# A change to a kernel

A Trainium2 kernel in Tile for eight cores. Each change is traced through the code before it is run; then its result is given, and at the end why.

## The inputs

From the reference program:

~~~python
D_MODEL = 1024
BATCH = 1
SEQ = 128
DEPTH = 2
DEC_BATCH = 1
DEC_SEQ = 512
PAST_LEN = 128
GRID_W = 64
HEAD_DIM = 64
N_HEADS = 8
N_KV_HEADS = 2
ATTN_WIDTH = N_HEADS * HEAD_DIM
KV_WIDTH = N_KV_HEADS * HEAD_DIM
POOL_WIDTH = D_MODEL - ATTN_WIDTH
POOL_WINDOWS = (2, 4, 8, 16)
N_POOL_GROUPS = 4
POOL_GROUP_DIM = POOL_WIDTH // N_POOL_GROUPS
IN_WIDTH = ATTN_WIDTH + 2 * KV_WIDTH + POOL_WIDTH
D_FF = 2816
CONV_WIDTH = 3
Q_BLOCK = 128
ROPE_THETA = 10000.0
EPS = 1e-6
N_MOD = 6
kernel_name = 'hybrid_attn_pool_diffusion_trunk'
_drawn_inputs = setup_float32
def setup_float32(seed: int = 0) -> dict:
    key = jax.random.key(0)
    ks = jax.random.split(key, 24)
    nrm = jax.random.normal
    f32 = jnp.float32
    d = D_MODEL
    return {
        'x_prompt': nrm(ks[0], (BATCH, SEQ, d), f32),
        'x_sample': nrm(ks[1], (DEC_BATCH, DEC_SEQ, d), f32),
        'cache_k': nrm(ks[2], (DEC_BATCH, DEPTH, PAST_LEN, N_KV_HEADS, HEAD_DIM), f32),
        'cache_v': nrm(ks[3], (DEC_BATCH, DEPTH, PAST_LEN, N_KV_HEADS, HEAD_DIM), f32),
        'c': nrm(ks[4], (DEC_BATCH, d), f32),
        'c_ctx': nrm(ks[5], (d,), f32),
        'w_mod': nrm(ks[6], (DEPTH, d, N_MOD * d), f32) * (0.5 * d ** -0.5),
        'b_mod': nrm(ks[7], (DEPTH, N_MOD * d), f32) * 0.01,
        'norm1_g': 1.0 + 0.05 * nrm(ks[8], (DEPTH, d), f32),
        'w_in': nrm(ks[9], (DEPTH, d, IN_WIDTH), f32) * d ** -0.5,
        'q_norm_g': 1.0 + 0.05 * nrm(ks[10], (DEPTH, HEAD_DIM), f32),
        'k_norm_g': 1.0 + 0.05 * nrm(ks[11], (DEPTH, HEAD_DIM), f32),
        'w_pool': nrm(ks[12], (DEPTH, N_POOL_GROUPS, POOL_GROUP_DIM, POOL_GROUP_DIM), f32) * POOL_GROUP_DIM ** -0.5,
        'pool_scale': 1.0 + 0.05 * nrm(ks[13], (DEPTH, POOL_WIDTH), f32),
        'w_out': nrm(ks[14], (DEPTH, d, d), f32) * d ** -0.5,
        'norm2_g': 1.0 + 0.05 * nrm(ks[15], (DEPTH, d), f32),
        'w_up': nrm(ks[16], (DEPTH, d, 2 * D_FF), f32) * d ** -0.5,
        'conv_w': nrm(ks[17], (DEPTH, CONV_WIDTH, 2 * D_FF), f32) * CONV_WIDTH ** -0.5,
        'conv_b': nrm(ks[18], (DEPTH, 2 * D_FF), f32) * 0.01,
        'w_down': nrm(ks[19], (DEPTH, D_FF, d), f32) * D_FF ** -0.5,
        'final_norm_g': 1.0 + 0.05 * nrm(ks[20], (d,), f32),
    }
def setup_float32(seed=0):
    import zlib
    import numpy as np
    out = dict(_drawn_inputs(seed))
    spreads = {}
    factors = {'cache_k': 8.0,
     'cache_v': 6.665,
     'b_mod': 3.696,
     'q_norm_g': 8.0,
     'pool_scale': 3.926,
     'conv_b': 8.0}
    for name, (base, spread) in spreads.items():
        noise = np.random.default_rng([zlib.crc32(name.encode()), seed]).standard_normal(out[name].shape)
        drawn = base * np.exp(spread * noise) if base else spread * noise
        out[name] = __import__('jax').numpy.asarray(drawn.astype(out[name].dtype))
    for name, factor in factors.items():
        out[name] = (out[name] * factor).astype(out[name].dtype)
    return out
def setup_inputs():
    return {k: jnp.asarray(v).astype(jnp.bfloat16) for k, v in setup_float32(0).items()}
~~~

## The kernel

This version passes the check below.

~~~python
import numpy as np
from concourse import mybir
import concourse.bass as bass
BF = mybir.dt.bfloat16
F32 = mybir.dt.float32
HF = mybir.dt.float16
AF = mybir.ActivationFunctionType
OP = mybir.AluOpType
AX = mybir.AxisListType
PSUM = bass.MemoryType.PSUM
EPS = 1e-6
NT = 640
CH = [(0, 256, 0), (256, 256, 0), (512, 128, 1)]
GROUPS = [list(range(8))]
MW = [128, 128, 96]
def input_shard_spec():
    eight = ("core_a", "core_b", "hbm")
    return {
        "x_sample": (None, None, eight),
        "x_prompt": (None, None, eight),
        "c": (None, eight),
        "c_ctx": (eight,),
        "w_mod": (None, eight, None),
        "norm1_g": (None, eight),
        "norm2_g": (None, eight),
        "final_norm_g": (eight,),
        "w_out": (None, None, eight),
        "w_down": (None, eight, None),
        "cache_k": (None, None, None, "core_a", None),
        "cache_v": (None, None, None, "core_a", None),
    }
def _tables():
    import ml_dtypes
    bf = ml_dtypes.bfloat16
    ident = np.eye(128, dtype=np.float32)
    blk = np.zeros((128, 128), np.float32)
    blk[:64, :64] = 1.0 / 64
    blk[64:, 64:] = 1.0 / 64
    perm = np.zeros((128, 128), np.float32)
    for m in range(128):
        if (m % 32) < 16:
            perm[m + 16, m] = -1.0
        else:
            perm[m - 16, m] = 1.0
    t = np.arange(512)
    inv = (10000.0 ** (-np.arange(16, dtype=np.float32) / 16)).astype(np.float32)
    pos = np.stack([(t // 64), (t % 64)]).astype(np.float32)
    ang = np.zeros((128, 512), np.float32)
    for p in range(128):
        d = p % 64
        ang[p] = pos[d // 32] * inv[d % 16]
    cos, sin = np.cos(ang), np.sin(ang)
    pb = np.zeros((4, 128, 6, 128), np.float32)
    def band(w, L):
        m = np.zeros((L, L), np.float32)
        for q in range(L):
            lo, hi = max(q - w // 2, 0), min(q + (w - w // 2), L)
            m[lo:hi, q] = 1.0 / (hi - lo)
            m[q, q] -= 1.0
        return m
    for gi, w in enumerate((2, 4, 8, 16)):
        m = band(w, 512)
        pb[gi, :, 0] = m[0:128, 0:128]
        pb[gi, :, 1] = m[128:256, 128:256]
        pb[gi, :, 2] = m[384:512, 384:512]
        pb[gi, :, 3] = m[0:128, 128:256]
        pb[gi, :, 4] = m[256:384, 128:256]
        pb[gi, :, 5] = band(w, 128)
    small = np.concatenate([ident, blk, perm], axis=1)
    trig = np.concatenate([cos, sin], axis=1)
    return small.astype(bf), trig.astype(np.float16), pb.reshape(512, 768).astype(np.float16)
class _InOrder:
    def __init__(self, tc, engine):
        self._tc, self._engine = tc, engine
    def __getattr__(self, name):
        call = getattr(self._engine, name)
        def run(*args, **kw):
            return self._tc.keep_in_program_order(call(*args, **kw))
        return run
def kernel(tc, ins, outs):
    nc = tc.nc
    V, S, T = (_InOrder(tc, e) for e in (nc.vector, nc.scalar, nc.tensor))
    G, SP = _InOrder(tc, nc.gpsimd), nc.sync
    small_np, trig_np, pool_np = _tables()
    d_small = nc.inline_tensor(small_np, name="tab_small")
    d_trig = nc.inline_tensor(trig_np, name="tab_trig")
    d_pool = nc.inline_tensor(pool_np, name="tab_pool")
    pid = SP.partition_id()
    kvh = pid // 4
    pgrp = pid // 2
    import contextlib
    es = contextlib.ExitStack()
    with es:
        cp = es.enter_context(tc.tile_pool(name="const", bufs=1))
        wp = es.enter_context(tc.tile_pool(name="work", bufs=2))
        pm = es.enter_context(tc.tile_pool(name="pm", bufs=4, space=PSUM))
        ps2 = es.enter_context(tc.tile_pool(name="ps2", bufs=2, space=PSUM))
        def ct(shape, dt, name, tag=None):
            return cp.tile(shape, dt, name=name, tag=tag or name)
        def table(name):
            S.preload_act_table_set(name)
        def tab(inst):
            return inst
        def scoped(label):
            def deco(fn):
                def run(*a):
                    tag = "_".join(str(v) for v in a if isinstance(v, int))
                    with nc.named_scope(f"{label}_{tag}"):
                        return fn(*a)
                return run
            return deco
        chain = {"after": None, "prev": [], "depth": 2}
        sync = mybir.DependencyInfo(mybir.DependencyClass.Sync, mybir.DependencyReason.DATA)
        def load(out, in_):
            d = SP.dma_start(out=out, in_=in_)
            if chain["after"] is not None:
                tc.add_manual_dep(d.ins, chain["after"].ins.name, sync, reason="later load")
                depth = chain["depth"]
                if len(chain["prev"]) >= depth:
                    tc.add_manual_dep(d.ins, chain["prev"][-depth].ins.name, sync, reason="few loads in flight")
                chain["prev"].append(d)
        crow = ct([2, 128], BF, "crow")
        SP.dma_start(out=crow[0:1, :], in_=ins["c"][:, :])
        SP.dma_start(out=crow[1:2, :], in_=ins["c_ctx"].rearrange("(o f) -> o f", o=1))
        tbl = ct([128, 384], BF, "tbl")
        SP.dma_start(out=tbl[:], in_=d_small[:, :])
        ident, blk, perm = tbl[:, 0:128], tbl[:, 128:256], tbl[:, 256:384]
        xown = ct([128, 5, 128], BF, "xown")
        SP.dma_start(out=xown[:, 0:4, :], in_=ins["x_sample"][0].rearrange("(j p) f -> p j f", p=128))
        SP.dma_start(out=xown[:, 4, :], in_=ins["x_prompt"][0])
        wmod = [ct([128, 6144], BF, "wmod0", "wmod"), None]
        def load_wmod(l, j0, j1):
            load(out=wmod[l][:, j0 * 1024:j1 * 1024], in_=ins["w_mod"][l][:, j0 * 1024:j1 * 1024])
        load_wmod(0, 0, 1)
        load_wmod(0, 1, 2)
        ov = ct([19, 128], BF, "ov")
        G.dma_start(out=ov[12:14, :], in_=ins["norm1_g"][:, :])
        SP.dma_start(out=ov[0:12, :], in_=ins["b_mod"].rearrange("l (j f) -> (l j) f", f=1024)[:, bass.ds(pid * 128, 128)])
        G.dma_start(out=ov[14:16, :], in_=ins["norm2_g"][:, :])
        G.dma_start(out=ov[16:17, :], in_=ins["final_norm_g"].rearrange("(o f) -> o f", o=1))
        G.dma_start(out=ov[17:19, 0:64], in_=ins["q_norm_g"][:, :])
        G.dma_start(out=ov[17:19, 64:128], in_=ins["k_norm_g"][:, :])
        win = [ct([128, 8, 512], BF, "win0")]
        wup = [ct([128, 8, 704], BF, "wup0")]
        wdn = [ct([128, 3, 1024], BF, "wdn0")]
        weff = [ct([128, 8, 128], HF, f"weff{l}") for l in range(2)]
        wo2 = [ct([128, 4, 128], BF, "wo20", "wo2")]
        wo1 = [ct([128, 8, 128], BF, "wo10", "wo1")]
        wpl = [ct([128, 4, 128], BF, "wpl0", "wpl")]
        crk_t = ct([128, 2, 64], BF, "crk")
        vuc_t = ct([128, 2, 128], BF, "vuc")
        kgb_t = ct([128, 2, 64], BF, "kgb")
        crk = [crk_t[:, l, :] for l in range(2)]
        vuc = [vuc_t[:, l, :] for l in range(2)]
        kgb = [kgb_t[:, l, :] for l in range(2)]
        cv = ct([8, 704], BF, "cv")
        psr = ct([8, 128], BF, "psr")
        def load_qk(l):
            w = ins["w_in"][l].rearrange("(k p) f -> p k f", p=128)
            load(out=win[l][:, :, 0:64], in_=w[:, :, bass.ds(pid * 64, 64)])
            load(out=win[l][:, :, 64:128], in_=w[:, :, bass.ds(kvh * 64 + 512, 64)])
        def load_vu(l):
            w = ins["w_in"][l].rearrange("(k p) f -> p k f", p=128)
            load(out=win[l][:, :, 128:192], in_=w[:, :, bass.ds(kvh * 64 + 640, 64)])
            load(out=win[l][:, :, 192:256], in_=w[:, :, bass.ds(pid * 64 + 768, 64)])
        def load_kv_all(l):
            w = ins["w_in"][l].rearrange("(k p) f -> p k f", p=128)
            load(out=win[l][:, :, 256:512], in_=w[:, :, 512:768])
        def load_out(l):
            w = ins["w_out"][l]
            load(out=wo1[l][64:128, :, :], in_=w[0:512, :].rearrange("(r c) n -> c r n", c=64))
            load(out=wo2[l][:], in_=w[512:1024, :].rearrange("(g d) n -> d g n", d=128))
            load(out=wpl[l][:], in_=ins["w_pool"][l].rearrange("g c d -> c g d"))
        def load_ffn(l):
            w = ins["w_up"][l].rearrange("(k p) f -> p k f", p=128)
            load(out=wup[l][:, :, 0:352], in_=w[:, :, bass.ds(pid * 352, 352)])
            load(out=wup[l][:, :, 352:704], in_=w[:, :, bass.ds(pid * 352 + 2816, 352)])
            load(out=wdn[l][:, 0:2, :], in_=ins["w_down"][l, 0:256, :].rearrange("(k p) f -> p k f", p=128))
            load(out=wdn[l][0:96, 2, :], in_=ins["w_down"][l, 256:352, :])
        trig = ct([128, 1024], HF, "trig")
        ptab = ct([128, 6, 128], HF, "ptab")
        load_qk(0)
        for h in range(2):
            SP.dma_start(out=cv[0:6, h * 352:h * 352 + 352], in_=ins["conv_w"].rearrange("l c f -> (l c) f")[:, bass.ds(pid * 352 + h * 2816, 352)])
            SP.dma_start(out=cv[6:8, h * 352:h * 352 + 352], in_=ins["conv_b"][:, bass.ds(pid * 352 + h * 2816, 352)])
        def load_rest(l):
            load_kv_all(l)
        eps_t = ct([128, 1], F32, "eps_t")
        V.memset(eps_t[:], EPS)
        lnb = ct([128, 1], F32, "lnb")
        V.memset(lnb[:], 0.0)
        V.memset(lnb[0:64, :], float(np.log(0.125)))
        ones_c = ct([128, 1], BF, "ones_c")
        V.memset(ones_c[:], 1.0)
        ones8 = ct([8, 128], F32, "ones8")
        V.memset(ones8[:], 1.0)
        X = ct([128, NT], F32, "X")
        kT = [ct([65, 640], HF, f"kT{l}") for l in range(2)]
        kTp = [ct([65, 128], HF, f"kTp{l}") for l in range(2)]
        qT = [ct([65, NT], HF, f"qT{l}") for l in range(2)]
        vu = [ct([128, 5, 192], HF, f"vu{l}") for l in range(2)]
        nmp = ct([128, 5, 65], HF, "nmp")
        Z = [ct([128, 514], HF, f"Z{m}") for m in range(6)]
        Zp = [ct([128, 130], HF, f"Zp{m}") for m in range(6)]
        def init_rest():
            V.memset(nmp[:], 0.0)
            for m in range(6):
                V.memset(Z[m][:, 0:514:513], 0.0)
                V.memset(Zp[m][:, 0:130:129], 0.0)
            for l in range(2):
                V.memset(kT[l][64:65, :], 1.0)
                V.memset(kTp[l][64:65, :], 1.0)
                V.memset(vu[l][:, :, 0:64], 1.0)
                V.memset(vuc_t[:, l, 0:64], 1.0)
        def per_chunk(fn):
            return [fn(ci, c) for ci, c in enumerate(CH)]
        mod_r = [ct([128, 8, 4], F32, "modr0"), ct([128, 8, 8], F32, "modr1"), ct([128, 8, 12], F32, "modr2")]
        mix_r = [per_chunk(lambda ci, c: ct([128, 8, c[1]], HF, f"mixr_{ci}"))] * 2
        ag2_r = [per_chunk(lambda ci, c: ct([128, 8, c[1]], HF, f"ag2r_{ci}"))] * 2
        ag2_q = [per_chunk(lambda ci, c: ct([8, c[1]], F32, f"ag2q_{ci}"))] * 2
        dn_r = [per_chunk(lambda ci, c: ct([128, 8, c[1]], HF, f"dnr_{ci}"))] * 2
        ag1_q = per_chunk(lambda ci, c: ct([8, c[1]], F32, f"ag1q_{ci}"))
        fin_b = per_chunk(lambda ci, c: ct([128, 4 * (c[1] // 128) * 130], F32, f"finr_{ci}"))
        ag1_r = [fin_b[ci][:, 0:4 * W].bitcast(HF).rearrange("p (r w) -> p r w", r=8) for ci, (t0, W, s) in enumerate(CH)]
        fin_r = [fin_b[ci][:].rearrange("p (r w) -> p r w", r=8) for ci, (t0, W, s) in enumerate(CH)]
        shared = [t[:] for t in mod_r]
        for grp in (mix_r[0], ag2_r[0], ag2_q[0], dn_r[0], ag1_q, fin_b):
            shared += [t[:] for t in grp]
        cc = es.enter_context(tc.collective(replica_groups=GROUPS, shared_outs=shared, sems=42))
        sems = iter(cc.sems)
        def ag(dst, src):
            sem = next(sems)
            inc = cc.remote_dma_broadcast_einops(dst[:], src, remote_sem=sem, repeat="R p f -> S p R f")
            cc.wait_inc(sem, inc, acquire=[dst[:]])
        def ag_row(dst, src):
            sem = next(sems)
            inc = cc.remote_dma_broadcast_einops(dst[:], src, remote_sem=sem, repeat="R p f -> S (R p) f")
            cc.wait_inc(sem, inc, acquire=[dst[:]])
        def a2a(dst, src):
            sem = next(sems)
            inc = cc.remote_dma_broadcast_einops(dst[:], src, remote_sem=sem, rearrange="R p S f -> S p R f")
            cc.wait_inc(sem, inc, acquire=[dst[:]])
        def mm(out, lhsT, rhs, k, n):
            return T.matmul(out, lhsT, rhs, start=(k == 0), stop=(k == n - 1))
        def bank(name="acc"):
            return pm.tile([128, 512], F32, name=name, tag="acc")
        csil = ct([2, 128], HF, "csil")
        table("silu_and_others")
        tab(S.activation(csil[:], crow[:], AF.Silu))
        table("natural_log_exp_and_others")
        p = bank()
        mm(p[:, 0:2], csil[:], ident[0:2, 0:2], 0, 1)
        sT = ct([128, 2], HF, "sT")
        V.tensor_copy(sT[:], p[:, 0:2])
        ovT = ct([128, 19], F32, "ovT")
        m = [ct([128, 6, 2], F32, f"m{l}") for l in range(2)]
        @scoped('mod_send')
        def mod_send(l, j0, j1, i):
            n = j1 - j0
            pj = bank()
            for r in range(8):
                for j in range(n):
                    c = (r * n + j) * 2
                    o = (j0 + j) * 1024 + r * 128
                    mm(pj[:, c:c + 2], wmod[l][:, o:o + 128], sT[:], 0, 1)
            ms = wp.tile([128, 8, 12], F32, name="ms", tag="ms")
            V.tensor_copy(ms[:, :, 0:2 * n], pj[:, 0:16 * n].rearrange("p (r f) -> p r f", r=8))
            a2a(mod_r[i], ms[:, :, 0:2 * n])
        @scoped('mod_recv')
        def mod_recv(l, j0, j1, i):
            n = j1 - j0
            red = wp.tile([128, 12], F32, name="red", tag="red")
            V.tensor_reduce(red[:, 0:2 * n], mod_r[i][:].rearrange("p r f -> p f r"), AX.X, OP.add)
            V.tensor_tensor(
                m[l][:, j0:j1, :],
                red[:, 0:2 * n].rearrange("p (j s) -> p j s", s=2),
                ovT[:, 6 * l + j0:6 * l + j1].unsqueeze(2).to_broadcast([128, n, 2]),
                OP.add,
            )
        G1 = [ct([128, 2], F32, f"G1{l}") for l in range(2)]
        G2 = [ct([128, 2], F32, f"G2{l}") for l in range(2)]
        def prep_ov():
            p = bank()
            mm(p[:, 0:19], ov[:], ident[0:19, 0:19], 0, 1)
            V.tensor_copy(ovT[:], p[:, 0:19])
        cw = ct([128, 6, 8], F32, "cw")
        cosg = [ct([128, 512], HF, f"cosg{l}") for l in range(2)]
        permg = [ct([128, 128], HF, f"permg{l}") for l in range(2)]
        pscT = ct([128, 8], F32, "pscT")
        @scoped('prep_att')
        def prep_att(l):
            V.tensor_scalar(cosg[l][:], trig[:, 0:512], ovT[:, 17 + l:18 + l], None, OP.mult)
            V.tensor_scalar(permg[l][:], perm, ovT[:, 17 + l:18 + l], None, OP.mult)
            p = bank()
            mm(p[0:64, 0:128], crk[l], ident, 0, 1)
            V.tensor_copy(kT[l][0:64, 0:128], p[0:64, 0:128])
        wplT = [None, None]
        wos = [None, None]
        @scoped('prep_pool')
        def prep_pool(l):
            if l == 0:
                p = bank()
                mm(p[:, 0:8], psr[:], ident[0:8, 0:8], 0, 1)
                V.tensor_copy(pscT[:], p[:, 0:8])
            G.tensor_copy(weff[l][64:128, :, :], wo1[l][64:128, :, :])
            wos[l] = wp.tile([128, 4, 128], HF, name="wos", tag="wos", bufs=1)
            for g in range(4):
                G.tensor_scalar(wos[l][:, g, :], wo2[l][:, g, :], pscT[:, 4 * l + g:4 * l + g + 1], None, OP.mult)
        def prep_out(l):
            p = bank()
            for g in range(4):
                mm(p[:, g * 128:(g + 1) * 128], wpl[l][:, g, :], ident, 0, 1)
            wplT[l] = wp.tile([128, 4, 128], HF, name="wplT", tag="wplT", bufs=1)
            S.activation(wplT[l][:].rearrange("p g d -> p (g d)"), p[:], AF.Copy)
            yield
            for hh in range(2):
                p = bank()
                for r in range(4 * hh, 4 * hh + 4):
                    g, half = r // 2, r % 2
                    mm(p[0:64, (r % 4) * 128:(r % 4 + 1) * 128], wplT[l][:, g, half * 64:half * 64 + 64], wos[l][:, g, :], 0, 1)
                dst = weff[l][0:64, 4 * hh:4 * hh + 4, :].rearrange("p r n -> p (r n)")
                if hh == l:
                    S.activation(dst, p[0:64, :], AF.Copy)
                else:
                    V.tensor_copy(dst, p[0:64, :])
            yield
        def mcol(mt):
            return (mt // 3) * 352 + (mt % 3) * 128
        @scoped('prep_cw')
        def prep_cw():
            for mt in range(6):
                w = MW[mt % 3]
                p = bank()
                mm(p[0:w, 0:8], cv[:, mcol(mt):mcol(mt) + w], ident[0:8, 0:8], 0, 1)
                V.tensor_copy(cw[0:w, mt, :], p[0:w, 0:8])
        class Stage:
            def __init__(self, label, gen):
                self.label, self.gen = label, gen
            def __call__(self, n=1):
                out = None
                for _ in range(n):
                    with nc.named_scope(self.label):
                        out = next(self.gen)
                return out
            def rest(self):
                with nc.named_scope(self.label):
                    for _ in self.gen:
                        pass
        def stage(label):
            def deco(fn):
                def make(*a):
                    tag = "_".join(str(v) for v in a if isinstance(v, int))
                    return Stage(f"{label}_{tag}", fn(*a))
                return make
            return deco
        PREP_OUT = stage('prep_out')(prep_out)
        def warm(n):
            p = bank("warm")
            for _ in range(n):
                T.matmul(p[:], ident, trig[:, 0:512], start=True, stop=True)
        @stage('P')
        def P(l, ci, h):
            t0, W, s = CH[ci]
            def vu_tile(j):
                jt = t0 // 128 + j
                p = bank("pvu")
                for k in range(8):
                    mm(p[:, 0:128], h[:, k, j * 128:(j + 1) * 128], win[l][:, k, 128:256], k, 8)
                if s:
                    V.tensor_copy(vu[l][:, jt, 64:192], p[:, 0:128])
                else:
                    S.activation(vu[l][:, jt, 64:192], p[:, 0:128], AF.Copy)
            p = bank("pqk")
            for k in range(8):
                mm(p[:, 0:W], win[l][:, k, 0:128], h[:, k, :], k, 8)
            y = wp.tile([128, W], HF, name="y", tag=f"y{W}")
            if s:
                V.tensor_copy(y[:], p[:, 0:W])
            else:
                S.activation(y[:], p[:, 0:W], AF.Copy)
            sq = wp.tile([128, W], BF, name="sq", tag=f"sq{W}")
            V.tensor_tensor(sq[:], y[:], y[:], OP.mult)
            yield
            vu_tile(0)
            yield
            pms = bank("pms")
            mm(pms[:, 0:W], blk, sq[:], 0, 1)
            ln = wp.tile([128, W], F32, name="ln", tag=f"ln{W}")
            rs = wp.tile([128, W], HF, name="rs", tag=f"rs{W}")
            S.activation(ln[:], pms[:, 0:W], AF.Ln, bias=eps_t[:])
            S.activation(rs[:], ln[:], AF.Exp, bias=lnb[:], scale=-0.5)
            t1 = wp.tile([128, W], HF, name="t1", tag=f"t1{W}")
            if s == 0:
                prot = bank("prot")
                mm(prot[:, 0:W], permg[l][:], y[:], 0, 1)
                t2 = wp.tile([128, W], HF, name="t2", tag=f"t2{W}")
                V.tensor_tensor(t1[:], y[:], cosg[l][:, t0:t0 + W], OP.mult)
                V.tensor_tensor(t2[:], prot[:, 0:W], trig[:, 512 + t0:512 + t0 + W], OP.mult)
                V.tensor_tensor(t1[:], t1[:], t2[:], OP.add)
                kd = kT[l][0:64, 128 + t0:128 + t0 + W]
            else:
                V.tensor_scalar(t1[:], y[:], ovT[:, 17 + l:18 + l], None, OP.mult)
                kd = kTp[l][0:64, 0:W]
            V.tensor_tensor(kd, t1[64:128, :], rs[64:128, :], OP.mult)
            V.tensor_tensor(qT[l][0:64, t0:t0 + W], t1[0:64, :], rs[0:64, :], OP.mult)
            yield
            if s == 0:
                vu_tile(1)
                yield
            else:
                p = bank("pkv")
                for k in range(8):
                    mm(p[:, 0:256], h[:, k, :], win[l][:, k, 256:512], k, 8)
                kv = wp.tile([128, 256], F32, name="kv", tag="kv", bufs=1)
                S.activation(kv[:], p[:, 0:256], AF.Copy)
                yield
                kvo = wp.tile([128, 256], BF, name="kvo", tag="kvo", bufs=1)
                ksq = wp.tile([128, 128], F32, name="ksq", tag="ksq", bufs=1)
                kss = wp.tile([128, 2], F32, name="kss", tag="kss")
                for hh in range(2):
                    S.activation(ksq[:, hh * 64:hh * 64 + 64], kv[:, hh * 64:hh * 64 + 64], AF.Square, accum_out=kss[:, hh:hh + 1])
                S.activation(kss[:], kss[:], AF.Ln, bias=eps_t[:], scale=1.0 / 64)
                S.activation(kss[:], kss[:], AF.Exp, scale=-0.5)
                G.tensor_copy(kvo[:, 128:256], kv[:, 128:256])
                for hh in range(2):
                    V.scalar_tensor_tensor(kvo[:, hh * 64:hh * 64 + 64], kv[:, hh * 64:hh * 64 + 64], kss[:, hh:hh + 1], kgb[l], OP.mult, OP.mult)
                SP.dma_start(out=outs[2][0, l].rearrange("t h d -> t (h d)"), in_=kvo[:, 0:128])
                SP.dma_start(out=outs[3][0, l].rearrange("t h d -> t (h d)"), in_=kvo[:, 128:256])
                yield
        @stage('ATT')
        def ATT(l, ci):
            t0, W, s = CH[ci]
            nq = W // 128
            nk = 640 if s == 0 else 128
            nkt = nk // 128
            keys = kT[l] if s == 0 else kTp[l]
            for j in range(nq):
                jt = t0 // 128 + j
                sc = ps2.tile([128, 640], F32, name="sc", tag="wide")
                q = qT[l][0:64, jt * 128:(jt + 1) * 128]
                T.matmul(sc[:, 0:min(nk, 512)], q, keys[0:64, 0:min(nk, 512)], start=True, stop=True)
                if nk > 512:
                    T.matmul(sc[:, 512:640], q, keys[0:64, 512:640], start=True, stop=True)
                V.tensor_reduce(nmp[:, jt, 64:65], sc[:, 0:nk], AX.X, OP.max, negate=True)
                yield
            pn = bank("pn")
            for j in range(nq):
                jt = t0 // 128 + j
                T.matmul(pn[0:65, j * 128:(j + 1) * 128], nmp[:, jt, :], ident, start=True, stop=True)
            if ci == 1:
                V.tensor_copy(qT[l][64:65, t0:t0 + W], pn[64:65, 0:W])
            else:
                S.activation(qT[l][64:65, t0:t0 + W], pn[64:65, 0:W], AF.Copy)
            yield
            PT = wp.tile([128, nkt, W], HF, name="PT", tag=f"PT{s}", bufs=2 - s)
            qa = qT[l][0:65, t0:t0 + W]
            for j0 in range(0, nkt, 2):
                n = min(2, nkt - j0)
                p = bank("pst")
                for j in range(j0, j0 + n):
                    T.matmul(p[:, (j - j0) * W:(j - j0 + 1) * W], keys[0:65, j * 128:(j + 1) * 128], qa, start=True, stop=True)
                S.activation(PT[:, j0:j0 + n, :], p[:, 0:n * W].rearrange("p (j w) -> p j w", w=W), AF.Exp)
                yield
            po = bank("po")
            for j in range(nkt):
                if s == 0:
                    vv = vuc[l][:, 0:128] if j == 0 else vu[l][:, j - 1, 0:128]
                else:
                    vv = vu[l][:, 4, 0:128]
                mm(po[:, 0:W], vv, PT[:, j, :], j, nkt)
            ln = wp.tile([128, W], F32, name="aln", tag=f"ln{W}")
            rec = wp.tile([128, W], F32, name="rec", tag=f"rec{W}")
            S.activation(ln[64:128, :], po[0:64, 0:W], AF.Ln)
            S.activation(rec[64:128, :], ln[64:128, :], AF.Exp, scale=-1.0)
            V.tensor_tensor(msgs[ci][64:128, :], po[64:128, 0:W], rec[64:128, :], OP.mult)
            ag(mix_r[l][ci], msgs[ci][:])
            yield
        msgs = [ct([128, W], HF, f"msg{ci}") for ci, (t0, W, s) in enumerate(CH)]
        @stage('POOL')
        def POOL(l, ci):
            t0, W, s = CH[ci]
            pp = bank("pp")
            for j in range(W // 128):
                jt = t0 // 128 + j
                if s:
                    srcs = [(4, 5)]
                else:
                    srcs = [(jt, 0 if jt == 0 else 2 if jt == 3 else 1)]
                    if jt > 0:
                        srcs.append((jt - 1, 3))
                    if jt < 3:
                        srcs.append((jt + 1, 4))
                for i, (sj, b) in enumerate(srcs):
                    mm(pp[0:64, j * 128:(j + 1) * 128], vu[l][:, sj, 128:192], ptab[:, b, :], i, len(srcs))
            if s:
                V.tensor_copy(msgs[ci][0:64, :], pp[0:64, 0:W])
            else:
                S.activation(msgs[ci][0:64, :], pp[0:64, 0:W], AF.Copy)
            yield
        @stage('SQ')
        def SQ(ci, dstq):
            t0, W, s = CH[ci]
            xq = wp.tile([128, W], BF, name="xq", tag=f"xq{W}")
            S.activation(xq[:], X[:, t0:t0 + W], AF.Square)
            yield
            pq = bank("pq")
            mm(pq[0:1, 0:W], ones_c[:], xq[:], 0, 1)
            qr = wp.tile([1, W], F32, name="qr", tag=f"qr{W}")
            last = S.activation(qr[:], pq[0:1, 0:W], AF.Copy)
            ag_row(dstq, qr[:])
            yield last
        @stage('H')
        def H(ci, Gs, sh, dst, dstq):
            t0, W, s = CH[ci]
            pr = bank("pr")
            mm(pr[:, 0:W], ones8[:], dstq[:], 0, 1)
            ln = wp.tile([128, W], F32, name="rln", tag=f"ln{W}")
            rb = wp.tile([128, W], F32, name="rb", tag=f"rec{W}")
            S.activation(ln[:], pr[:, 0:W], AF.Ln, bias=eps_t[:], scale=1.0 / 1024)
            S.activation(rb[:], ln[:], AF.Exp, scale=-0.5)
            yield
            xs = wp.tile([128, W], F32, name="xs", tag=f"xs{W}")
            V.scalar_tensor_tensor(xs[:], X[:, t0:t0 + W], Gs[:, s:s + 1], rb[:], OP.mult, OP.mult)
            hs = wp.tile([128, W], HF, name="hs", tag=f"hs{W}")
            last = V.tensor_scalar(hs[:], xs[:], sh[:, s:s + 1], None, OP.add)
            ag(dst, hs[:])
            yield last
        @stage('O')
        def O(l, ci):
            t0, W, s = CH[ci]
            p = bank("po2")
            for k in range(8):
                mm(p[:, 0:W], weff[l][:, k, :], mix_r[l][ci][:, k, :], k, 8)
            V.scalar_tensor_tensor(X[:, t0:t0 + W], p[:, 0:W], m[l][:, 2, s:s + 1], X[:, t0:t0 + W], OP.mult, OP.add)
            yield
        C0 = [ct([128, 640], HF, f"C0_{mt}") for mt in range(6)]
        act = [ct([128, NT], HF, f"act{i}") for i in range(3)]
        first_u = []
        @stage('U')
        def U(l, ci):
            t0, W, s = CH[ci]
            h = ag2_r[l][ci]
            o = 512 if s else 0
            a, b = (0, W) if s else (0, 255) if t0 == 0 else (255, 512)
            n = b - a
            def finish(i):
                w = MW[i]
                sl = wp.tile([128, 264], HF, name="sl", tag="sl")
                S.activation(sl[0:w, 0:n], C0[i][0:w, o + a:o + b], AF.Silu)
                E = V if i == 2 or s else G
                E.tensor_tensor(act[i][0:w, o + a:o + b], sl[0:w, 0:n], C0[3 + i][0:w, o + a:o + b], OP.mult)
            for i in range(3):
                w = MW[i]
                for half in range(2):
                    mt = half * 3 + i
                    p = bank("pu")
                    for k in range(8):
                        first_u.append(mm(p[0:w, 0:W], wup[l][:, k, mcol(mt):mcol(mt) + w], h[:, k, :], k, 8))
                    z = Z[mt] if s == 0 else Zp[mt]
                    zt = t0 if s == 0 else 0
                    S.activation(z[0:w, 1 + zt:1 + zt + W], p[0:w, 0:W], AF.Copy)
                    cc0 = C0[mt][0:w, t0:t0 + W]
                    bias, scale = cw[0:w, mt, 6 + l:7 + l], cw[0:w, mt, 3 * l + 1:3 * l + 2]
                    if half and i:
                        V.tensor_scalar(cc0, z[0:w, 1 + zt:1 + zt + W], scale, bias, OP.mult, OP.add)
                    else:
                        S.activation(cc0, p[0:w, 0:W], AF.Identity, bias=bias, scale=scale)
                    cx = C0[mt][0:w, o + a:o + b]
                    for tap in (0, 2):
                        V.scalar_tensor_tensor(cx, z[0:w, a + tap:b + tap], cw[0:w, mt, 3 * l + tap:3 * l + tap + 1], cx, OP.mult, OP.add)
                    if half == 0 and i and not s:
                        finish(i - 1)
                    yield
            for i in range(0 if s else 2, 3):
                finish(i)
            yield
        @stage('D')
        def D(l, ci):
            t0, W, s = CH[ci]
            src = mix_r[l][ci]
            for mp in range(4):
                p = bank("pd")
                for mi in range(2):
                    mo = mp * 2 + mi
                    for k in range(3):
                        w = MW[k]
                        mm(p[:, mi * W:(mi + 1) * W], wdn[l][0:w, k, mo * 128:(mo + 1) * 128], act[k][0:w, t0:t0 + W], k, 3)
                o = src[:, 2 * mp:2 * mp + 2, 0:W]
                i = p[:, 0:2 * W].rearrange("p (m w) -> p m w", w=W)
                if mp % 2:
                    S.activation(o, i, AF.Copy)
                else:
                    V.tensor_copy(o, i)
                if mp == 3:
                    a2a(dn_r[l][ci], src[:, :, 0:W])
                yield
        @stage('R')
        def R(l, ci):
            t0, W, s = CH[ci]
            p = bank("prd")
            for k in range(8):
                mm(p[:, 0:W], ident, dn_r[l][ci][:, k, :], k, 8)
            V.scalar_tensor_tensor(X[:, t0:t0 + W], p[:, 0:W], m[l][:, 5, s:s + 1], X[:, t0:t0 + W], OP.mult, OP.add)
            yield
        @stage('FIN')
        def FIN(ci):
            t0, W, s = CH[ci]
            n = W // 128
            xg = wp.tile([128, W], HF, name="xg", tag=f"hs{W}")
            V.tensor_scalar(xg[:], X[:, t0:t0 + W], ovT[:, 16:17], None, OP.mult)
            xq = wp.tile([128, W], BF, name="xq", tag=f"xq{W}")
            S.activation(xq[:], X[:, t0:t0 + W], AF.Square)
            fm = wp.tile([128, 130], F32, name="fm", tag="fm", bufs=3)
            p = bank("pf")
            pq = bank("pfq")
            for j in range(n):
                mm(p[:, j * 128:(j + 1) * 128], xg[:, j * 128:(j + 1) * 128], ident, 0, 1)
            for j in range(n):
                mm(pq[:, j:j + 1], xq[:, j * 128:(j + 1) * 128], ones_c[:], 0, 1)
            S.activation(fm[:, 0:W // 2].bitcast(HF), p[:, 0:W], AF.Copy)
            V.tensor_copy(fm[:, W // 2:W // 2 + n], pq[:, 0:n])
            ag(fin_r[ci], fm[:, 0:W // 2 + n])
            yield
            fr = fin_r[ci]
            ss = wp.tile([128, 2], F32, name="ss", tag="ss")
            V.tensor_reduce(ss[:, 0:n], fr[:, :, W // 2:W // 2 + n].rearrange("p r n -> p n r"), AX.X, OP.add)
            rr = wp.tile([128, 2], F32, name="rr", tag="rr")
            S.activation(rr[:, 0:n], ss[:, 0:n], AF.Ln, bias=eps_t[:], scale=1.0 / 1024)
            S.activation(rr[:, 0:n], rr[:, 0:n], AF.Exp, scale=-0.5)
            for j in range(n):
                ot = wp.tile([128, 8, 128], BF, name="ot", tag="ot", bufs=5)
                src = fr[:, :, j * 64:(j + 1) * 64].bitcast(HF)
                V.tensor_scalar(ot[:, 0:5, :], src[:, 0:5, :], rr[:, j:j + 1], None, OP.mult)
                S.activation(ot[:, 5:8, :], src[:, 5:8, :], AF.Copy, scale=rr[:, j:j + 1])
                dst = outs[0][0] if s else outs[1][0, t0 + j * 128:t0 + (j + 1) * 128, :]
                SP.dma_start(out=dst, in_=ot[:].rearrange("p r f -> p (r f)"))
            yield
        @stage('ENTRY')
        def ENTRY(ci):
            t0, W, s = CH[ci]
            p = bank("px")
            for j in range(W // 128):
                mm(p[:, j * 128:(j + 1) * 128], xown[:, t0 // 128 + j, :], ident, 0, 1)
            V.tensor_copy(X[:, t0:t0 + W], p[:, 0:W])
            yield
        A1, A2, B = 0, 1, 2
        def h1(l, ci):
            return H(ci, G1[l], m[l][:, 0, :], ag1_r[ci], ag1_q[ci])
        def h2(l, ci):
            return H(ci, G2[l], m[l][:, 3, :], ag2_r[l][ci], ag2_q[l][ci])
        def go(*stages):
            out = None
            for st in stages:
                out = st(2) if st.label[0] in "HS" else st()
            return out
        go(ENTRY(B), ENTRY(A1), ENTRY(A2))
        go(SQ(B, ag1_q[B]), SQ(A1, ag1_q[A1]))
        mod_send(0, 0, 2, 0)
        chain["after"], chain["depth"] = go(SQ(A2, ag1_q[A2])), 8
        prep_ov()
        load_vu(0)
        load(out=trig[:], in_=d_trig[:, :])
        G.dma_start(out=crk_t[:], in_=ins["cache_k"][0, :, :, 0, :].rearrange("l t d -> t l d"))
        G.dma_start(out=vuc_t[:, :, 64:128], in_=ins["cache_v"][0, :, :, 0, :].rearrange("l t d -> t l d"))
        init_rest()
        mod_recv(0, 0, 2, 0)
        V.tensor_scalar(G1[0][:], m[0][:, 1, :], 1.0, ovT[:, 12:13], OP.add, OP.mult)
        last_h = go(h1(0, B), h1(0, A1), h1(0, A2))
        prep_att(0)
        chain["after"], chain["depth"] = last_h, 4
        load(out=ptab[:], in_=d_pool[bass.ds(pgrp * 128, 128), :].rearrange("p (b t) -> p b t", t=128))
        load_kv_all(0)
        load_out(0)
        load_wmod(0, 2, 4)
        load_wmod(0, 4, 6)
        load_ffn(0)
        G.dma_start(out=kgb_t[:].rearrange("p l d -> p (l d)"), in_=ins["k_norm_g"].rearrange("l d -> (l d)").partition_broadcast(128))
        G.dma_start(out=psr[:], in_=ins["pool_scale"].rearrange("l (g d) -> (l g) d", d=128))
        pb = P(0, B, ag1_r[B])
        ab = ATT(0, B)
        pb(2)
        for l in range(2):
            pa1, pa2 = P(l, A1, ag1_r[A1]), P(l, A2, ag1_r[A2])
            aa1, aa2 = ATT(l, A1), ATT(l, A2)
            hb, sb, ub = h2(l, B), SQ(B, ag2_q[l][B]), U(l, B)
            pa1(1)
            if l == 0:
                pb(1)
            pa1(1)
            if l == 0:
                ab(1)
            pa1(2)
            if l == 0:
                go(POOL(l, B))
                ab(1)
            pa2(1)
            ab(1)
            if l == 0:
                prep_cw()
            pa2(2)
            ab(1)
            pa2(1)
            if l == 0:
                prep_pool(0)
            go(POOL(l, A1))
            aa1(2)
            go(POOL(l, A2))
            aa2(1)
            aa1(1)
            aa2(1)
            aa1(2)
            aa2(1)
            aa1(1)
            if l == 0:
                mod_send(0, 2, 6, 1)
                po = PREP_OUT(0)
                po(1)
            aa2(2)
            aa1(1)
            aa2(1)
            if l == 0:
                po(1)
                mod_recv(0, 2, 6, 1)
                V.tensor_scalar(G2[0][:], m[0][:, 4, :], 1.0, ovT[:, 14:15], OP.add, OP.mult)
            go(O(l, B))
            sb(1)
            aa2(1)
            sb(1)
            pb(1)
            hb(2)
            ha1, ha2, sa1, sa2 = h2(l, A1), h2(l, A2), SQ(A1, ag2_q[l][A1]), SQ(A2, ag2_q[l][A2])
            go(O(l, A1))
            sa1(1)
            pb(1)
            sa1(1)
            ub(1)
            go(O(l, A2))
            sa2(1)
            ha1(1)
            sa2(1)
            ha1(1)
            ub(2)
            ha2(1)
            ub(1)
            ha2(1)
            ub(2)
            table("silu_and_others")
            u1, u2 = U(l, A1), U(l, A2)
            u1(1)
            if l == 0:
                prep_att(1)
                chain["after"], chain["depth"] = first_u[-1], 4
                wmod[1] = ct([128, 6144], BF, "wmod1", "wmod")
                load_wmod(1, 0, 2)
                load_wmod(1, 2, 4)
                load_wmod(1, 4, 6)
                wo1.append(ct([128, 8, 128], BF, "wo11", "wo1"))
                wo2.append(ct([128, 4, 128], BF, "wo21", "wo2"))
                wpl.append(ct([128, 4, 128], BF, "wpl1", "wpl"))
                win.append(ct([128, 8, 512], BF, "win1"))
                wup.append(ct([128, 8, 704], BF, "wup1"))
                wdn.append(ct([128, 3, 1024], BF, "wdn1"))
                load_qk(1)
                load_vu(1)
                load_out(1)
                load_kv_all(1)
            u1(1)
            ub(1)
            u1(4)
            u2(1)
            u1(1)
            u2(5)
            if l == 0:
                mod_send(1, 0, 6, 2)
                prep_pool(1)
            d1, d2, db = D(l, A1), D(l, A2), D(l, B)
            u2(1)
            db(4)
            table("natural_log_exp_and_others")
            d1(4)
            if l == 0:
                hb, ha1, ha2 = h1(1, B), h1(1, A1), h1(1, A2)
                sb, sa1, sa2 = SQ(B, ag1_q[B]), SQ(A1, ag1_q[A1]), SQ(A2, ag1_q[A2])
                mod_recv(1, 0, 6, 2)
                V.tensor_scalar(G1[1][:], m[1][:, 1, :], 1.0, ovT[:, 13:14], OP.add, OP.mult)
                V.tensor_scalar(G2[1][:], m[1][:, 4, :], 1.0, ovT[:, 15:16], OP.add, OP.mult)
                go(R(l, B))
                sb(1)
                d2(1)
                sb(1)
                d2(2)
                hb(1)
                d2(1)
                hb(1)
                pb, ab = P(1, B, ag1_r[B]), ATT(1, B)
                go(R(l, A1))
                sa1(1)
                pb(1)
                sa1(1)
                pb(1)
                go(R(l, A2))
                ha1(1)
                sa2(1)
                pb(1)
                sa2(1)
                ha1(1)
                po = PREP_OUT(1)
                po(1)
                go(POOL(1, B))
                ab(1)
                ha2(1)
                po(1)
                last_h = ha2(1)
                ab(1)
                chain["after"], chain["depth"] = last_h, 4
                load_ffn(1)
            else:
                f = [FIN(ci) for ci in (A1, A2, B)]
                go(R(l, B))
                d2(1)
                go(f[B])
                d2(3)
                go(R(l, A1), f[A1], f[B], R(l, A2), f[A2], f[A1], f[A2])
~~~

## The check

Each version is built for the chip and then run in the instruction-level simulator with its race detector on. The run must end, and the outputs must be finite and agree with the reference within bounds. A version can fail by a data race, a semaphore race, a deadlock, NaN or inf, wrong values, a read of memory that it has not written, or a refusal by the build. The simulator fills memory that was never written with NaN and refuses most reads of bytes that still belong to an earlier tile. Tile gives a tile its slot at its first write; tiles of one tag take their slots in the order in which the code first writes them, while other ready work may be reordered; a deadlock over slots is found when the kernel is built. The race detector takes semaphore waits and drains, with what follows from them, as order. Queue order serves between TensorE's matmuls and transposes, except in the row-tile case below; on another engine it does not order a compute instruction's write after an earlier compute instruction's read, whatever the distance. It also counts as data races, when nothing orders them, two engines on one PSUM bank and 32-partition quadrant, reads included; two matmuls from different row tiles of one tiling mode into one bank and quadrant; and two Pool instructions in which different Q7 cores both read or both write the same 16 partitions, the cores being counted from each operand's start partition. A wait on an engine's compute instruction covers its earlier compute instructions. Most reads of SBUF or PSUM bytes last written under another tensor's name are refused, padding included.

## Change 1, to the kernel above

~~~diff
--- before.py
+++ after.py
@@ -171,10 +171,12 @@
             load(out=wo1[l][64:128, :, :], in_=w[0:512, :].rearrange("(r c) n -> c r n", c=64))
             load(out=wo2[l][:], in_=w[512:1024, :].rearrange("(g d) n -> d g n", d=128))
             load(out=wpl[l][:], in_=ins["w_pool"][l].rearrange("g c d -> c g d"))
-        def load_ffn(l):
+        def load_up(l):
             w = ins["w_up"][l].rearrange("(k p) f -> p k f", p=128)
-            load(out=wup[l][:, :, 0:352], in_=w[:, :, bass.ds(pid * 352, 352)])
-            load(out=wup[l][:, :, 352:704], in_=w[:, :, bass.ds(pid * 352 + 2816, 352)])
+            for h in range(2):
+                for k in (0, 4):
+                    load(out=wup[l][:, k:k + 4, h * 352:h * 352 + 352], in_=w[:, k:k + 4, bass.ds(pid * 352 + h * 2816, 352)])
+        def load_down(l):
             load(out=wdn[l][:, 0:2, :], in_=ins["w_down"][l, 0:256, :].rearrange("(k p) f -> p k f", p=128))
             load(out=wdn[l][0:96, 2, :], in_=ins["w_down"][l, 256:352, :])
         trig = ct([128, 1024], HF, "trig")
@@ -501,12 +503,15 @@
         def SQ(ci, dstq):
             t0, W, s = CH[ci]
             xq = wp.tile([128, W], BF, name="xq", tag=f"xq{W}")
-            S.activation(xq[:], X[:, t0:t0 + W], AF.Square)
+            if s:
+                V.tensor_tensor(xq[:], X[:, t0:t0 + W], X[:, t0:t0 + W], OP.mult)
+            else:
+                S.activation(xq[:], X[:, t0:t0 + W], AF.Square)
             yield
             pq = bank("pq")
             mm(pq[0:1, 0:W], ones_c[:], xq[:], 0, 1)
             qr = wp.tile([1, W], F32, name="qr", tag=f"qr{W}")
-            last = S.activation(qr[:], pq[0:1, 0:W], AF.Copy)
+            last = V.tensor_copy(qr[:], pq[0:1, 0:W]) if s else S.activation(qr[:], pq[0:1, 0:W], AF.Copy)
             ag_row(dstq, qr[:])
             yield last
         @stage('H')
@@ -561,13 +566,14 @@
                     S.activation(z[0:w, 1 + zt:1 + zt + W], p[0:w, 0:W], AF.Copy)
                     cc0 = C0[mt][0:w, t0:t0 + W]
                     bias, scale = cw[0:w, mt, 6 + l:7 + l], cw[0:w, mt, 3 * l + 1:3 * l + 2]
-                    if half and i:
+                    if half and i == 2:
                         V.tensor_scalar(cc0, z[0:w, 1 + zt:1 + zt + W], scale, bias, OP.mult, OP.add)
                     else:
                         S.activation(cc0, p[0:w, 0:W], AF.Identity, bias=bias, scale=scale)
-                    cx = C0[mt][0:w, o + a:o + b]
-                    for tap in (0, 2):
-                        V.scalar_tensor_tensor(cx, z[0:w, a + tap:b + tap], cw[0:w, mt, 3 * l + tap:3 * l + tap + 1], cx, OP.mult, OP.add)
+                    for tap, mm_ in (((0, mt - 3), (0, mt), (2, mt - 3), (2, mt)) if half else ()):
+                        zz = Z[mm_] if s == 0 else Zp[mm_]
+                        cx = C0[mm_][0:w, o + a:o + b]
+                        V.scalar_tensor_tensor(cx, zz[0:w, a + tap:b + tap], cw[0:w, mm_, 3 * l + tap:3 * l + tap + 1], cx, OP.mult, OP.add)
                     if half == 0 and i and not s:
                         finish(i - 1)
                     yield
@@ -662,18 +668,18 @@
         load(out=trig[:], in_=d_trig[:, :])
         G.dma_start(out=crk_t[:], in_=ins["cache_k"][0, :, :, 0, :].rearrange("l t d -> t l d"))
         G.dma_start(out=vuc_t[:, :, 64:128], in_=ins["cache_v"][0, :, :, 0, :].rearrange("l t d -> t l d"))
-        init_rest()
         mod_recv(0, 0, 2, 0)
         V.tensor_scalar(G1[0][:], m[0][:, 1, :], 1.0, ovT[:, 12:13], OP.add, OP.mult)
         last_h = go(h1(0, B), h1(0, A1), h1(0, A2))
+        init_rest()
         prep_att(0)
-        chain["after"], chain["depth"] = last_h, 4
+        chain["after"], chain["depth"] = last_h, 3
         load(out=ptab[:], in_=d_pool[bass.ds(pgrp * 128, 128), :].rearrange("p (b t) -> p b t", t=128))
+        load_out(0)
+        for j in range(2, 6):
+            load_wmod(0, j, j + 1)
+        load_up(0)
         load_kv_all(0)
-        load_out(0)
-        load_wmod(0, 2, 4)
-        load_wmod(0, 4, 6)
-        load_ffn(0)
         G.dma_start(out=kgb_t[:].rearrange("p l d -> p (l d)"), in_=ins["k_norm_g"].rearrange("l d -> (l d)").partition_broadcast(128))
         G.dma_start(out=psr[:], in_=ins["pool_scale"].rearrange("l (g d) -> (l g) d", d=128))
         pb = P(0, B, ag1_r[B])
@@ -701,45 +707,47 @@
             ab(1)
             pa2(1)
             if l == 0:
+                mod_send(0, 2, 6, 1)
                 prep_pool(0)
+                po = PREP_OUT(0)
             go(POOL(l, A1))
             aa1(2)
             go(POOL(l, A2))
+            if l == 0:
+                po(1)
             aa2(1)
             aa1(1)
             aa2(1)
             aa1(2)
             aa2(1)
             aa1(1)
-            if l == 0:
-                mod_send(0, 2, 6, 1)
-                po = PREP_OUT(0)
-                po(1)
-            aa2(2)
+            aa2(1)
+            go(O(l, B))
+            sb(1)
+            aa2(1)
             aa1(1)
             aa2(1)
+            sb(1)
             if l == 0:
                 po(1)
                 mod_recv(0, 2, 6, 1)
                 V.tensor_scalar(G2[0][:], m[0][:, 4, :], 1.0, ovT[:, 14:15], OP.add, OP.mult)
-            go(O(l, B))
-            sb(1)
             aa2(1)
-            sb(1)
+            hb(2)
             pb(1)
-            hb(2)
             ha1, ha2, sa1, sa2 = h2(l, A1), h2(l, A2), SQ(A1, ag2_q[l][A1]), SQ(A2, ag2_q[l][A2])
             go(O(l, A1))
             sa1(1)
             pb(1)
+            ub(1)
             sa1(1)
-            ub(1)
             go(O(l, A2))
             sa2(1)
             ha1(1)
+            ub(1)
             sa2(1)
             ha1(1)
-            ub(2)
+            ub(1)
             ha2(1)
             ub(1)
             ha2(1)
@@ -754,6 +762,7 @@
                 load_wmod(1, 0, 2)
                 load_wmod(1, 2, 4)
                 load_wmod(1, 4, 6)
+                load_down(0)
                 wo1.append(ct([128, 8, 128], BF, "wo11", "wo1"))
                 wo2.append(ct([128, 4, 128], BF, "wo21", "wo2"))
                 wpl.append(ct([128, 4, 128], BF, "wpl1", "wpl"))
@@ -795,25 +804,26 @@
                 pb, ab = P(1, B, ag1_r[B]), ATT(1, B)
                 go(R(l, A1))
                 sa1(1)
-                pb(1)
+                po = PREP_OUT(1)
+                po(1)
                 sa1(1)
-                pb(1)
                 go(R(l, A2))
+                sa2(1)
                 ha1(1)
-                sa2(1)
                 pb(1)
                 sa2(1)
                 ha1(1)
-                po = PREP_OUT(1)
+                pb(1)
+                ha2(1)
+                pb(1)
+                last_h = ha2(1)
                 po(1)
                 go(POOL(1, B))
                 ab(1)
-                ha2(1)
-                po(1)
-                last_h = ha2(1)
                 ab(1)
                 chain["after"], chain["depth"] = last_h, 4
-                load_ffn(1)
+                load_up(1)
+                load_down(1)
             else:
                 f = [FIN(ci) for ci in (A1, A2, B)]
                 go(R(l, B))
~~~

### Trace

1. The hunks in the diff's order.
   - `load_ffn` splits into `load_up` (four loads of `wup[l][:, k:k+4, ...]`) and `load_down` (`wdn[l]`).
   - `SQ` for the prompt chunk squares and copies on Vector: `xq`, `qr`, PSUM `pq`.
   - `U` delays the taps of both halves to the `half` trip (buffers `Z`/`Zp`, `C0`, `cw`), and `half and i` becomes `half and i == 2`.
   - `init_rest` moves behind the first `h1` group, chain depth becomes 3, and the load order changes (`wo1`, `wo2`, `wpl`, `wmod0`, `wup0`, `win0`).
   - In the layer loop, `mod_send(0, 2, 6, 1)` and `PREP_OUT(0)` move earlier, `O(l, B)` moves earlier, and `sb`, `hb`, `pb`, `ub` are reordered.
   - `load_down(0)` follows the second-layer `wmod` loads.
   - At the end of layer 0, `PREP_OUT(1)`, `pb`, `ha1`, `ha2` are reordered, then `load_up(1)` and `load_down(1)`.

2. Load split. For h=0, k=0 the destination is `[:, 0:4, 0:352]`; k=4 gives `4:8`; h=1 gives columns 352:704 from source offset `pid * 352 + 2816`. The union is all 8 × 704 columns of `wup`. `load_down` keeps the two old `wdn` writes (three k-slices, the last of 96 partitions). `load_down(0)` is written in the code before `D(0, ...)` is first stepped by `db(4)`, so D finds a writer. Closed.

3. `SQ` on Vector. `V.tensor_tensor(xq, X, X)` has two SBUF inputs that both start at partition 0, hence one quadrant. `V.tensor_copy(qr[:], pq[0:1, 0:W])` has one PSUM input and an SBUF output. The Trainium skill's PSUM page allows VectorE a read there. Both operands are legal.

4. `U` by hand. Trips run i=0 half 0 (mt 0), half 1 (mt 3), i=1 (mt 1, 4), i=2 (mt 2, 5). Could `finish(i - 1)` run before the taps? At i=1, half 0, it reads `C0[0]` and `C0[3]`; the trip i=0, half 1 had `mm_` = 0, 3, 0, 3 with taps 0, 0, 2, 2, so both are complete. The last trip handles 2 and 5, and the tail finishes i=2. The width `w = MW[i]` is the same for mt and mt-3. For A1 the range is 0:255 and tap 2 reads `Z` columns 2:257, all written by A1. For A2 the range is 255:512; column 255 of `C0` has its base from A1. `C0` at i=1, half 1 now comes from ScalarE out of `p`, which is still live in that trip. Closed by the loop order.

5. Step counts. `U` has 7 yields: ub gets 1+1+1+1+2+1 = 7. The prompt's `P` has 5: layer 0 gives 2+1+1+1, and layer 1 gives three steps at the end of layer 0 and two later. The prompt's `ATT` has 4, which `ab` meets in both layers. A2's `ATT` has 2 score steps, pn, three steps over the key tiles and the final one, 7 in all: seven `aa2(1)` calls stand in the new text, so the counts agree.

6. `init_rest` moved. It writes `nmp`, `Z` edges, row 64 of `kT`/`kTp`, and the ones columns of `vu` and `vuc_t`. The first readers are `ATT`, `POOL` and `U`, which come later in the code. `prep_att` writes `kT` rows 0:64 only. Closed.

7. Layer 0 around `O(0, B)`. The new order is: `mod_send(0, 2, 6, 1)`, `prep_pool(0)`, `po = PREP_OUT(0)`, POOL A1, `aa1(2)`, POOL A2, first `po(1)`, several `aa1`/`aa2` steps, `go(O(l, B))`, `sb(1)`, `aa2(1)`, `aa1(1)`, `aa2(1)`, `sb(1)`, second `po(1)`, `mod_recv(0, 2, 6, 1)`. Who writes what `O(0, B)` reads?
   - `O` executes `mm(p[:, 0:W], weff[l][:, k, :], mix_r[l][ci][:, k, :], k, 8)`, reading all 128 partitions of `weff[0]`.
   - Rows 64:128 come from `G.tensor_copy(weff[l][64:128, :, :], ...)` in `prep_pool(0)`, before.
   - Rows 0:64 come from `dst = weff[l][0:64, 4 * hh:4 * hh + 4, :]...` in `prep_out`. That code stands after the generator's first `yield`.
   - The first `po(1)` runs only the `wpl` transposes and the copy to `wplT`. The `weff` rows belong to the second `po(1)`, which stands after `go(O(l, B))`.

8. Could the dependency tracking pull that write ahead of the read? Dependencies follow the order in which the code traces accesses, so a write traced after the read becomes a write-after-read and must wait for the read. Besides, TensorE calls go through `keep_in_program_order`: the `wplT`-by-`wos` products feeding rows 0:64 are issued after `O(0, B)`'s matmuls. No schedule lets `weff[0][0:64]` be written first.

9. A second operand in the same stage: `m[l][:, 2, s:s + 1]` in `O`'s `V.scalar_tensor_tensor`. `m[0][:, 0:2]` is written by `mod_recv(0, 0, 2, 0)`; column 2 is written only by `mod_recv(0, 2, 6, 1)`, also after `O(0, B)`. That scalar has no writer either when it is read. Tile `m0` has its slot from the earlier partial write, so the read lands in bytes nobody has filled.

10. Were those bytes filled by anything earlier under these names? `weff0` and `m0` have their own tags in a pool with `bufs=1`, and no memset in the code touches them. In layer 1 the same position is harmless: `PREP_OUT(1)` gets both steps at the end of layer 0, and `mod_recv(1, 0, 6, 2)` precedes it. The fault belongs to layer 0 alone.

11. The rest. `PREP_OUT(1)` starts after `prep_pool(1)`, so `wos[1]` exists. `sa2(1)` twice precedes `ha2(1)`, and `sa1` completes before `ha1`. `hb(2)` in layer 0 follows the `G2[0]` line. `mod_send(0, 2, 6, 1)` follows the four one-slice loads in the code. These close.

12. Weighing: steps 7 to 9 show two reads of never-written SBUF, certain on every schedule. The first met is the matmul over `weff[0]` partitions 0:63, then the gate `m[0][:, 2, 1:2]`. Such memory holds NaN, so NaN in `X` would be the consequence; the root event is the unwritten read itself. The forecast is a failure by reading memory never written, with NaN as the next likeliest report.

Verdict before the run: it reads memory that it has not written, or goes out of bounds (chance of passing: 3 in 100).

### Result

The version read memory that it had not written, or went out of bounds.

~~~text
concourse.bass_interp.WorkerFailure: Worker process crashed during simulation: 1 (exit code 1), 2 (exit code 1), 3 (exit code 1), 4 (exit code 1), 6 (exit code 1), 7 (exit code 1), 8 (exit code 1)
Worker 1 raised RuntimeError: Attempt to read data for sbuf tensor weff0_129 (id: 14) accessed memory that's partially uninitialized
(The other workers' errors are in this exception's `raised`, and on stderr.)
~~~

## Trying a fix

Steps 7 to 9 found this: worker 1's `weff0_129` is `weff[0]`, and `129` and `id: 14` only identify the tensor. A repair must put the second `po(1)` and also `mod_recv(0, 2, 6, 1)` before `go(O(l, B))`. Moving them keeps the change's early `O`.

~~~diff
--- before.py
+++ after.py
@@ -723,4 +723,8 @@
             aa1(1)
             aa2(1)
+            if l == 0:
+                po(1)
+                mod_recv(0, 2, 6, 1)
+                V.tensor_scalar(G2[0][:], m[0][:, 4, :], 1.0, ovT[:, 14:15], OP.add, OP.mult)
             go(O(l, B))
             sb(1)
@@ -729,8 +733,4 @@
             aa2(1)
             sb(1)
-            if l == 0:
-                po(1)
-                mod_recv(0, 2, 6, 1)
-                V.tensor_scalar(G2[0][:], m[0][:, 4, :], 1.0, ovT[:, 14:15], OP.add, OP.mult)
             aa2(1)
             hb(2)
~~~

`weff[0][0:64]` and gate column 2 of `m[0]` now have writers before `O(0, B)`. `wos`, `wplT` and the send into `mod_r[1]` all precede the moved block, and no accumulator bank is held across a yield, so a slot deadlock is unlikely. Step counts are unchanged. The remaining risk is a second fault that the early stop hid, in the delayed taps, the late `load_down(0)` or reuse of a shared buffer between layers; each appears ordered. Chance of passing: 88 in 100.

The patched version passed the check.

The pass confirms that `weff[0][0:64]` and the gate columns of `m[0]` have their writers before the read; the patched version was not run on a chip. It cures the fault. The reduction in `mod_recv(0, 2, 6, 1)`, which waits for the received columns, now stands in Vector's order before the Vector work of `O(0, B)`, of the `sb` steps and of the last `aa1` step. Moving `go(O(l, B))` and both `sb(1)` calls down, in their order, would also do, at the cost of the early `O`. Neither moved call was tested alone.

## Why change 1 failed

The rule is from the check's own text: a version can fail by a read of memory that it has not written. Before the change, the last advance of `PREP_OUT(0)` and the receipt of the remaining modulation columns both stood in front of `go(O(l, B))`; the change put both behind it. A chip would be harmed: the code would add products formed partly with leftover weights, times a leftover gate, into `X` (not run).

The trace in hindsight. One detail is false: step 6 counts `POOL` among the first readers of what `init_rest` writes, but `POOL` reads columns 128:192 of `vu`, which `P` writes; the conclusion of that step stands. Step 7 decided it and holds. The recounts of step 5 agree with the code. The second fault, of step 9, is not named by the message, and no run showed it alone. The patched version's pass also settles the doubts on the split loads, the delayed taps and the moved `init_rest` as far as the check goes.

To carry over. When a change moves a consumer stage earlier among generator stages, find for each operand which call or generator advance writes it, range by range, and check that this call or advance stands before the consumer in the layer concerned.
